# A change to a kernel

A Trainium2 kernel in raw Bass. Each change is traced through the code before it is run; then its result is given, and at the end why.

## The inputs

From the reference program:

~~~python
D_MODEL = 1024
BATCH = 1
SEQ = 128
DEPTH = 2
DEC_BATCH = 1
DEC_SEQ = 512
PAST_LEN = 128
GRID_W = 64
N_BRANCH = 4
BRANCH_W = 512
POOL_WINDOWS = (2, 4, 8, 16)
POOL_GROUP = BRANCH_W // len(POOL_WINDOWS)
NAT_HEADS = 8
NAT_HD = 64
NAT_WIN_R = 8
NAT_WIN_C = 16
NAT_QBLK = 16
NAT_KBLK = 2 * NAT_WIN_C
CONV_W = 31
DIFF_HEADS = 4
DIFF_HD = 64
POOL_IN = BRANCH_W
NAT_IN = 3 * NAT_HEADS * NAT_HD
CONV_IN = 2 * BRANCH_W
DIFF_IN = 2 * (DIFF_HEADS * 2 * DIFF_HD) + DIFF_HEADS * 2 * DIFF_HD
IN_COLS = POOL_IN + NAT_IN + CONV_IN + DIFF_IN
PEER_HEADS = 8
PEER_NKEYS = 128
PEER_N = PEER_NKEYS * PEER_NKEYS
PEER_DK = 256
PEER_TOPK = 16
PEER_CHUNK = 128
QBLOCK = 128
ROPE_BASE = 10000.0
EPS = 1e-6
NEG_INF = -1e30
kernel_name = 'hybrid_diffusion_pool_nat_conv_diff_peer_step'
F32 = jnp.float32
~~~

The reference program's inputs, by name, type and shape:

~~~text
x_prompt: float32 [1, 128, 1024]
x_sample: float32 [1, 512, 1024]
cache_nat_k: float32 [1, 2, 128, 8, 64]
cache_nat_v: float32 [1, 2, 128, 8, 64]
cache_diff_k: float32 [1, 2, 128, 4, 2, 64]
cache_diff_v: float32 [1, 2, 128, 4, 128]
c: float32 [1, 1024]
c_ctx: float32 [1024]
w_ada: float32 [2, 1024, 6144]
b_ada: float32 [2, 6144]
norm1_g: float32 [2, 1024]
norm2_g: float32 [2, 1024]
w_in: float32 [2, 1024, 4608]
pool_w: float32 [2, 4, 128, 128]
pool_scale: float32 [2, 512]
nat_q_g: float32 [2, 64]
nat_k_g: float32 [2, 64]
nat_rel_bias: float32 [2, 8, 15, 31]
conv_w: float32 [2, 31, 512]
conv_b: float32 [2, 512]
conv_ln_g: float32 [2, 512]
conv_ln_b: float32 [2, 512]
diff_q_g: float32 [2, 64]
diff_k_g: float32 [2, 64]
diff_lambda_p: float32 [2, 4, 64]
diff_subln_g: float32 [2, 128]
w_branch: float32 [2, 4, 512, 1024]
w_gate: float32 [2, 1024, 4096]
b_gate: float32 [2, 4096]
w_out: float32 [2, 1024, 1024]
peer_w_query: float32 [2, 1024, 2048]
peer_sub_keys: float32 [2, 8, 2, 128, 128]
peer_u: float32 [2, 16384, 1024]
peer_v: float32 [2, 16384, 1024]
~~~

## The kernel

This version passes the check below. Parts that the changes do not touch are left out, as marked.

~~~python
import itertools
from contextlib import ExitStack
import concourse.bass as bass
import numpy as np
from concourse import mybir
F32 = mybir.dt.float32
U32 = mybir.dt.uint32
ALU = mybir.AluOpType
ACT = mybir.ActivationFunctionType
AX_X = mybir.AxisListType.X
ds = bass.ds
P = 128
D = 1024
KD = D // P
SEQ, LAT, PAST = 128, 512, 128
# ... lines 16 to 19 left out
EPS = 1e-6
NEG_INF = -1e30
GRID_W, ROWS = 64, 8
NJ, QB, KB = 4, 16, 32
WIN_C, WIN_R = 16, 8
COL0 = [min(max(j * QB - WIN_C // 2, 0), GRID_W - KB) for j in range(NJ)]
CONV_W = 31
POOL_WINDOWS = (2, 4, 8, 16)
PAD = 16
BW = 512
HEADS, NKEYS, TOPK = 8, 128, 16
NEXP = NKEYS * NKEYS
LOWEST = -3.0e38
PAIRS = HEADS * TOPK
GH = HEADS // 2
# ... lines 35 to 41 stand in the diff
    if _l + 1 < DEPTH:
        PASSES += [("A", _l + 1, 0, NADA)]
    PASSES += [("B", _l, C_MERGE, NCH), ("C", _l, C_OUT, NCH)]
ORDER = [(_s, _l, _c) for _s, _l, _lo, _hi in PASSES for _c in range(_lo, _hi)]
PLACE = {_k: _q for _q, _k in enumerate(ORDER)}
NPOS = len(ORDER)
def chunk_at(s, l, c):
    if s == "L":
        s = "F" if c < C_MERGE else "B"
    return PLACE[s, l, c]
def stored_at(q):
    s, l, c = ORDER[q]
    return NADA * l + c if s == "A" else NADA * DEPTH + NCH * l + c
S_PSC, S_CW, S_CB, S_LG, S_LB, S_SUB, S_BG = 0, 4, 128, 132, 136, 140, 141
NSMALL = 173
QK = [(b, t) for b in ("dq", "dk", "nq", "nk") for t in range(NL)]
LNM_AT, LNV_AT = 6, 11
JOBS = [("diff", h, t) for h in range(4) for t in range(NL)]
JOBS += [("nat", h, j) for h in range(8) for j in range(NL)]
NJOBS = len(JOBS)
NDIFF = 4 * NL
MAPS = [2 if kind == "diff" else 1 for kind, _, _ in JOBS]
MAP0 = [sum(MAPS[:n]) for n in range(NJOBS)]
# ... lines 65 to 74 stand in the diff
PJOBS = [("diff", h) for h in range(4)] + [("nat", h) for h in range(8)]
PMAPS = [2 if kind == "diff" else 1 for kind, _ in PJOBS]
PMAP0 = [sum(PMAPS[:n]) for n in range(len(PJOBS))]
NPJ, NPM = len(PJOBS), sum(PMAPS)
PJOB_AT = {K_ATT + (2 * j if j < 4 else j + 4): j for j in range(NPJ)}
def row_bank(l, n):
    return 1 + 2 * (n % 2) if l else (1, 6, 7)[n]
def gather_of(k):
    return PAIRS + 24 * k // 10
H_SUMS, H_NORM, H_QUERY, H_HN, HSTEPS = 9, 10, 13, 30, 32
HC = 2 * P
def norm_at(t):
    return 24 + 32 * t
ROUTE_FROM = gather_of(PSTEPS - 1) + 4
def half_of(k):
    return 2 + 36 * k // 10
UNIT, ENDS, TURN = {}, {}, {}
_held, _turns = [0] * 8, {"L": 0, "C": 0, "P": 0, "E": 0}
def unit(s, l, u, bank, c=None):
    UNIT[s, l, u] = (bank, _held[bank])
    _held[bank] += 1
    if c is None:
        TURN[s, l, u] = _turns[s]
        _turns[s] += 1
    else:
        ENDS[s, l, u] = chunk_at(s, l, c)
def with_norm(units):
    out = []
    for n, u in enumerate(units):
        out.append(u)
        out += ["lnm"] * (n == LNM_AT) + ["lnv"] * (n == LNV_AT)
# ... lines 106 to 114 stand in the diff
    names += [(u, ends.get(u)) for u in with_norm([f"{b}{t}" for b, t in QK])]
    names += [(f"pw{g}", None) for g in range(4)] + [(f"dr{h}", None) for h in range(4)]
    names += [(f"o{d}", C_OUT + d) for d in range(KD)] + [("q0", C_QUERY)]
    for n in range(1, 16):
        names += [(f"q{n}", C_QUERY + n), (f"s{n - 1}", None)]
    names += [("s15", None)]
    for n, (u, c) in enumerate(names):
        if u == "o0":
            unit("L", l, "rms2", 6)
        unit("L", l, u, 7 if u == "rms1" and l == 0 else n % 4, c)
def second_units(l):
    names = [(f"o{d}", C_OUT + d) for d in range(KD)] + [("rms2", None), ("q0", C_QUERY)]
    for n in range(1, 16):
        names += [(f"q{n}", C_QUERY + n), (f"s{n - 1}", None)]
    names += [("s15", None)]
    for n, (u, c) in enumerate(names):
# ... lines 131 to 139 stand in the diff
        unit("P", l, u, n % 4, c)
    for k in range(K_ATT, K_MERGE):
        if k in PJOB_AT:
            j = PJOB_AT[k]
            for i in range(PMAPS[j]):
                unit("P", l, f"S{j}.{i}", i if PJOBS[j][0] == "diff" else j % 2)
        if k - 3 in PJOB_AT:
            unit("P", l, f"T{PJOB_AT[k - 3]}", 2)
        if k - 4 in PJOB_AT:
            unit("P", l, f"V{PJOB_AT[k - 4]}", 3)
        if k == K_DR:
            unit("P", l, "dr", 3)
    names = [(f"o{d}", C_OUT + d) for d in range(KD)] + [("rms2", None), ("q0", C_QUERY)]
    for n in range(1, 16):
        names += [(f"q{n}", C_QUERY + n), (f"s{n - 1}", None)]
# ... lines 155 to 208 left out
def backbone(nc, xT, cT, w, ada, small, rowg, lamrow, clay, poolw, subk, rope, edge, mask, bias, ckn, ckd,
             cvn, cvd, experts, y_prompt, y_sample, o_nk, o_nv, o_dk, o_dv):
    with ExitStack() as cx:
# ... lines 212 to 219 left out
        arena = sb("arena", [P, 28800])
# ... lines 221 to 244 left out
        def at(tensor, start, *shape):
            n = int(np.prod(shape))
            v = tensor[:, start:start + n]
            if len(shape) == 1:
                return v
            names = "abcd"[:len(shape)]
            return v.rearrange(f"p ({' '.join(names)}) -> p {' '.join(names)}", **dict(zip(names, shape)))
        PADDED = LAT + 2 * PAD
        yT = at(arena, 0, 16, LAT)
        U = at(arena, 4096, 4, PADDED)
        acc = at(arena, 4096 + 4 * PADDED, 4, LAT)
        csqv = at(arena, 4096, 4, LAT)
        xs = at(arena, 0, NL, KD, P)
        A0, B0 = 8320, 15488
        sq = at(arena, A0, NL, KD, P)
        tsq, txs, trstd = at(arena, 6144, KD, P), at(arena, 7168, KD, P), at(T, 2560, P)
        dqT, dkT, dv = at(arena, A0, 4, LAT), at(arena, A0 + 2048, 4, TOK), at(arena, A0 + 4608, 5, BW)
        nqT, nkT = at(arena, B0, 4, LAT), at(arena, B0 + 2048, 4, TOK)
        vwin, nvc = at(arena, B0 + 4608, 8, BW), at(arena, B0 + 8704, BW)
        vst = at(arena, B0 + 4608, 2, BW)
        rstd = at(T, 0, LAT)
        merged = at(arena, 20608, 2, 4096)[:, :, 0:KD * HC].rearrange("p b (k c) -> p b k c", k=KD)
        gt = at(arena, 12416, 2, LAT)
        prod = at(arena, 13440, 2, LAT)
        droots = at(arena, 14464, 4, LAT)
        sq2, xs2 = at(arena, 4096, KD, HC), at(arena, 6144, 2, KD, P)
        rstd2, qst = at(T, 512, HC), at(T, 768, 2, HC)
        sk = at(arena, 26752, 16, NKEYS)
        scores = at(arena, 0, NL, 16, NKEYS)
        rows = at(arena, A0, NS, 2 * D)
# ... lines 275 to 279 left out
        obuf = at(arena, 24704, 2, D)
# ... lines 281 to 288 left out
        lroute, proute = routing(bsb, 256), routing(arena, 26752)
# ... lines 290 to 292 left out
        psq, pxs = at(arena, 0, KD, P), at(arena, 3072, KD, P)
        pdqT, pdkT, pdv = at(arena, 0, 4, P), at(arena, 512, 4, P), at(arena, 1024, BW)
        pnqT, pnkT, pnv = at(arena, 1536, 4, P), at(arena, 2048, 4, P), at(arena, 2560, BW)
        pmerged = at(arena, 3072, KD, P)
        psq2, pxs2 = at(arena, 0, KD, P), at(arena, 1024, KD, P)
        pscores = at(arena, 24704, 16, NKEYS)
        csil32 = at(arena, 28416, KD, 32)
        mrow = [at(arena, 16512, 2, 512), at(arena, 24704, 2, 512)]
        psk = at(arena, 4096, 16, NKEYS)
        pyT = at(arena, 24704, 16, P)
        pU, pacc, pcsq = at(arena, 26752, 4, PP), at(arena, 27392, 4, P), at(arena, 26752, 4, P)
        pwork = [at(arena, 27904 + i * PP, PP) for i in range(3)]
        pgt, pprod = at(arena, 27904, 2, P), at(arena, 28160, 2, P)
        prstd = at(T, 512, P)
        psg, ppt, pqst = at(T, 640, 2, P), at(T, 640, 2, P), at(T, 640, 2, P)
        prs = at(T, 896, P)
        pqsq, pqn = at(T, 1024, 512), at(T, 1536, 2, 512)
        pprob = at(T, 1024, 2, 2, P)
        pdsq, pdroots = at(T, 1536, 512), at(T, 2048, 512)
# ... lines 312 to 318 stand in the diff
        w_done = [sem(f"w_done{i}") for i in range(RING)]
        free = [sem(f"bank_free{i}") for i in range(8)]
        turn = {s: sem(f"unit_{s}") for s in "LCPE"}
        const_in, ctab, pool_own, x_in = sem("const_in"), sem("ctab"), sem("pool_own"), sem("x_in")
        csil_zero, csil_ok, ada_ok = sem("csil_zero"), sem("csil_ok"), sem("ada_ok")
        ada_row, ada_rows, ada_cols = sem("ada_row"), sem("ada_rows"), sem("ada_cols")
        dve_own, act_own = sem("dve_own"), sem("act_own")
        p_x, p_param, p_lam, p_sq, p_root, p_h = [sem(n) for n in ("p_x", "p_param", "p_lam", "p_sq", "p_root", "p_h")]
        p_lamsum, p_lamexp, p_uzero, p_conv, p_diff = [sem(n) for n in ("p_lamsum", "p_lamexp", "p_uzero", "p_conv", "p_diff")]
        p_qsq, p_qms, p_qroot, p_qfin, p_qevac, p_state = [sem(n) for n in ("p_qsq", "p_qms", "p_qroot", "p_qfin", "p_qevac", "p_state")]
        p_cen, p_csq, p_croot, p_cnorm, p_yconv = [sem(n) for n in ("p_cen", "p_csq", "p_croot", "p_cnorm", "p_yconv")]
        p_max, p_exp, p_prob, p_pt, p_out = [sem(n) for n in ("p_max", "p_exp", "p_prob", "p_pt", "p_out")]
        p_dsq, p_droot, p_ydiff = sem("p_dsq"), sem("p_droot"), sem("p_ydiff")
        p_half, p_gate, p_br, p_merged, p_subk = [sem(n) for n in ("p_half", "p_gate", "p_br", "p_merged", "p_subk")]
        p_idx, p_top, p_gexp, p_gok = sem("p_idx"), sem("p_top"), sem("p_gexp"), sem("p_gok")
# ... lines 334 to 341 left out
        vb_out, vb_in = [sem(f"vb_out{i}") for i in range(2)], sem("vb_in")
# ... lines 343 to 353 left out
        def bank(key, cols=512):
            return ps[:, UNIT[key][0], 0:cols]
# ... lines 356 to 358 left out
        def free_of(key):
            return free[UNIT[key][0]]
# ... lines 361 to 374 left out
        def wait_unit(eng, key):
            if key in ENDS:
                eng.wait_ge(w_done[ENDS[key] % RING], ENDS[key] // RING + 1)
            else:
                eng.wait_ge(turn[key[0]], TURN[key] + 1)
        def row_of(i):
            return prow0[i % 3] if i < EARLY else prow[i % NP]
# ... lines 382 to 410 left out
        def _(gp):
# ... lines 412 to 451 left out
            def prompt_mixer(l):
# ... lines 453 to 461 left out
                yield K_RMS1
                gp.memset(pU, 0.0).then_inc(p_uzero, 1)
                yield K_RMS1
                own.link(gp.memset(at(arena, 27904, 3 * PP), 0.0))
                for g, win in enumerate(POOL_WINDOWS):
                    yield K_POOL + g
                    wait_freed(gp, ("P", l, f"pl{g}"))
                    pause(gp)
                    own.link(gp.tensor_copy(pwork[0][:, PAD:PAD + SEQ], pyT[:, g, :]))
                    yield K_POOL + g
                    for means in pool_means(*pwork, SEQ, g, win):
                        yield K_POOL + g
# ... lines 474 to 486 left out
            for l in range(DEPTH):
                gp.wait_ge(h_ready, 24 * l + KD)
                if l == 0:
                    wait_unit(gp, ("P", 0, "s15"))
                pause(gp)
                gp.memset(U, 0.0).then_inc(u_zero, 1)
                own.link(gp.memset(at(bsb, 0, 3, PADDED), 0.0))
                gp.dma_start(dkT[:, :, LAT:TOK], ckd[l]).then_inc(ctx_in, 16)
                gp.dma_start(nkT[:, :, LAT:TOK], ckn[l]).then_inc(ctx_in, 16)
                gp.dma_start(dv[:, NL, :], cvd[l]).then_inc(ctx_in, 16)
                gp.dma_start(nvc, cvn[l]).then_inc(ctx_in, 16)
                work = [at(bsb, i * PADDED, PADDED) for i in range(3)]
                for g, win in enumerate(POOL_WINDOWS):
                    wait_freed(gp, ("L", l, f"pl{g}"))
                    pause(gp)
                    own.link(gp.tensor_copy(work[0][:, PAD:PAD + LAT], yT[:, g, :]))
                    for means in pool_means(*work, LAT, g, win):
# ... lines 504 to 513 stand in the diff
                    gp.indirect_dma_start(row_of(i), None, experts,
                                          bass.IndirectOffsetOnAxis(ap=peidx[:, i:i + 1], axis=0)).then_inc(p_row0[i % 3], 16)
                gp.wait_ge(p_acc, l * PAIRS + EARLY)
                pause(gp)
                vg = vscr.rearrange("(r c) n -> r c n", c=GRID_W)
                for j in range(NJ):
                    for half in range(2):
                        for r in range(4):
                            gp.dma_start(vwin[32 * r:32 * r + 32, 2 * j + half, :],
                                         vg[4 * half + r, COL0[j]:COL0[j] + KB, :]).then_inc(vb_in, 16)
                for h in range(8):
                    if h >= 2:
                        gp.wait_ge(m_ready, l * NMAPS + MAP0[NDIFF + NL * (h - 1)])
                    pause(gp)
                    bh = at(bsb, (h % 2) * 1024, NJ, ROWS * KB)
# ... lines 529 to 535 left out
                gp.wait_ge(p_idx, 2 * (l + 1))
# ... lines 537 to 569 left out
        def _(act):
            own = Chain(act, act_own)
            act.wait_ge(ctab, 16)
            act.wait_ge(csil_zero, 1)
            act.activation(csil32[:, :, 0:2], csil[:], ACT.Silu).then_inc(csil_ok, 1)
            def modulation_rows(l, n):
                act.wait_ge(ada_row, ADA_GROUPS * l + n + 1)
                need(act, ada_cols, ADA_GROUPS * l + n - 1)
                act.activation(mrow[l][:, n % 2, :], ps[:, row_bank(l, n), :], ACT.Copy).then_inc(ada_rows, 1)
            def prompt_mixer(l):
                def u(name):
                    return ("P", l, name)
                for k in range(PSTEPS):
                    if k == K_RMS1 + 1:
                        wait_freed(act, u("rms1"))
                        act.activation(prstd, prstd, ACT.Sqrt).then_inc(p_root, 1)
# ... lines 586 to 598 stand in the diff
                    if k in (K_DV + 3, K_NV + 3):
                        name, dst, out = (u("dv"), pdv, o_dv) if k == K_DV + 3 else (u("nv"), pnv, o_nv)
                        wait_unit(act, name)
                        need(act, p_state, 64 * l)
                        act.activation(dst, bank(name), ACT.Copy).then_inc(free_of(name), 1)
                        wait_freed(act, name)
                        pause(act)
                        act.dma_start(out[l * P:(l + 1) * P], dst).then_inc(p_state, 16)
                    for b, name in enumerate(PQK):
                        e = K_QK + 4 * b + 3
                        if k == e:
                            wait_unit(act, u(name))
                            if b:
                                act.wait_ge(p_qms, 4 * l + b)
                            act.activation(pqsq, bank(u(name)), ACT.Square).then_inc(p_qsq, 1)
# ... lines 614 to 616 left out
                        if k == e + 3:
                            wait_unit(act, u("t" + name))
                            dst = {"dq": pdqT, "dk": pdkT, "nq": pnqT, "nk": pnkT}[name]
                            op = act.activation(dst.rearrange("p h c -> p (h c)"), bank(u("t" + name)), ACT.Copy)
                            op.then_inc(free_of(u("t" + name)), 1)
# ... lines 622 to 628 left out
                    if k == K_PW:
                        wait_unit(act, u("pw"))
                        for g in range(4):
                            op = act.activation(pyT[:, g, :], bank(u("pw"))[:, g * P:(g + 1) * P], ACT.Copy, scale=sm[:, S_PSC + g:S_PSC + g + 1])
                            if g < 3:
                                own.tick(op)
                        op.then_inc(free_of(u("pw")), 1)
# ... lines 636 to 646 left out
                    if j is not None:
# ... lines 648 to 654 left out
                        for i in range(PMAPS[j]):
                            act.wait_ge(p_exp, l * NPM + PMAP0[j] + i + 1)
                            act.sem_inc(free_of(u(f"S{j}.{i}")), 1)
                    j = PJOB_AT.get(k - 3)
                    if j is not None:
                        wait_unit(act, u(f"T{j}"))
                        act.activation(ppt[:, j % 2, :], bank(u(f"T{j}"), P), ACT.Copy).then_inc(free_of(u(f"T{j}")), 1)
                    j = PJOB_AT.get(k - 4)
                    if j is not None:
# ... lines 664 to 667 left out
                        act.activation(pyT[lo:hi, row, :], bank(u(f"V{j}"), P)[lo:hi, :], ACT.Copy).then_inc(free_of(u(f"V{j}")), 1)
# ... lines 669 to 674 left out
                    if K_MERGE <= k < K_OUT:
                        s = k - K_MERGE
                        dp, i, dd = s // 8, s % 8 // 2, s % 2
                        wait_used(act, "P", l, C_MERGE + 12 * dp + 3 * i + dd)
# ... lines 679 to 691 left out
                    if 0 <= n < 16:
# ... lines 693 to 695 left out
                        act.activation(pqst[:, n % 2, :], bank(u(f"q{n}"), P), ACT.Copy).then_inc(free_of(u(f"q{n}")), 1)
                    if k == K_HN + 1:
                        wait_unit(act, u("hnb"))
                        for i, name in enumerate(("hna", "hnb")):
                            act.activation(htok(NL)[:, i * 512:(i + 1) * 512], bank(u(name)), ACT.Copy).then_inc(free_of(u(name)), 1)
# ... lines 701 to 706 left out
            def prompt_weights(l, which):
                for i in which:
# ... lines 709 to 714 left out
                    act.activation(weight_of(i), g, ACT.Copy, scale=pgate[:, i:i + 1]).then_inc(p_w, 1)
            mixer = prompt_mixer(0)
            for _ in range(K_RMS1 + 2):
# ... lines 718 to 730 left out
                act.activation(trstd, trstd, ACT.Sqrt).then_inc(tile_root, 1)
            modulation_rows(0, 0)
            squares_at = [K_MERGE + 20 + 2 * t for t in range(NL)]
            for k in range(K_RMS1 + 2, PSTEPS):
                next(mixer)
                if k in squares_at:
                    t = squares_at.index(k)
                    if t == 0:
                        act.wait_ge(x_in, 48)
                    act.activation(sq[:, t], x_sb[:, t], ACT.Square).then_inc(sq_ready, 1)
                if k == K_FRONT + 1:
                    first_root()
                if k in (K_ADA + 11, K_ADA + 23):
                    modulation_rows(0, 1 if k == K_ADA + 11 else 2)
# ... lines 745 to 758 stand in the diff
                for t in range(NL):
                    wait_unit(act, u(f"nv{t}"))
                    if t >= 2:
                        act.wait_ge(vb_out[t % 2], 32 * l + 16)
                    act.activation(vst[:, t % 2, :], bank(u(f"nv{t}")), ACT.Copy).then_inc(free_of(u(f"nv{t}")), 1)
                    wait_freed(act, u(f"nv{t}"))
                    pause(act)
                    act.dma_start(vscr[t * P:(t + 1) * P, :], vst[:, t % 2, :]).then_inc(vb_out[t % 2], 16)
                NQ = len(QK)
                def qk_square(n):
                    b, t = QK[n]
                    wait_unit(act, u(f"{b}{t}"))
                    if n >= 2:
                        act.wait_ge(qk_ms, NQ * l + n - 1)
# ... lines 773 to 778 left out
                def qk_out(n):
# ... lines 780 to 783 left out
                    if b == "nq":
                        for r in range(2):
                            s4 = src[:, :, r * 64:(r + 1) * 64].rearrange("p h (j c) -> p h j c", c=QB)
                            d4 = dst.rearrange("p h (j c) -> p h j c", c=P)[:, :, :, (2 * t + r) * QB:(2 * t + r + 1) * QB]
                            op = act.activation(d4, s4, ACT.Copy)
                            if r == 0:
                                own.tick(op)
                    else:
                        op = act.activation(dst[:, :, t * P:(t + 1) * P], src, ACT.Copy)
# ... lines 793 to 800 left out
                def conv_silu():
                    act.wait_ge(cnorm, l + 1)
                    for c in range(4):
                        kw = dict(scale=sm[:, S_LG + c:S_LG + c + 1], bias=sm[:, S_LB + c:S_LB + c + 1])
                        op = act.activation(yT[:, 4 + c, :], acc[:, c, :], ACT.Silu, **kw)
# ... lines 806 to 824 left out
                for g in range(4):
                    wait_unit(act, u(f"pw{g}"))
                    act.activation(yT[:, g, :], bank(u(f"pw{g}")), ACT.Copy, scale=sm[:, S_PSC + g:S_PSC + g + 1]).then_inc(free_of(u(f"pw{g}")), 1)
# ... lines 828 to 835 left out
                def job_out(n):
# ... lines 837 to 839 left out
                    if kind == "diff":
                        op = act.activation(yT[:, 12 + h, t * P:(t + 1) * P], src, ACT.Copy)
                    else:
                        lo = 64 * (h % 2)
                        row = yT[lo:lo + 64, 8 + h // 2, :]
                        dst = row.rearrange("p (r c) -> p r c", c=GRID_W)[:, :, t * QB:(t + 1) * QB]
                        op = act.activation(dst, src[lo:lo + 64, :].rearrange("p (r c) -> p r c", c=QB), ACT.Copy)
                    op.then_inc(o_evac, 1)
                for n, (kind, h, t) in enumerate(JOBS):
# ... lines 849 to 853 left out
                    act.activation(at(T, 2560, TOK)[:, 0:width], src, ACT.Copy).then_inc(pt_evac, 1)
# ... lines 855 to 860 left out
                for h in range(4):
                    act.activation(at(T, h * LAT, LAT), yT[:, 12 + h, :], ACT.Square).then_inc(dsq, 1)
# ... lines 863 to 865 left out
                for s in range(32):
                    dp, i, dd = s // 8, s % 8 // 2, s % 2
                    wait_used(act, "L", l, C_MERGE + 12 * dp + 3 * i + dd)
# ... lines 869 to 879 left out
                for n in range(16):
# ... lines 881 to 883 left out
                    act.activation(qst[:, n % 2, :], bank(u(f"q{n}"), HC), ACT.Copy).then_inc(free_of(u(f"q{n}")), 1)
                    prompt_weights(l, prompt_rows_at("query", n))
                def take_norm(t):
                    key = ("E", l, f"hn{t}")
                    wait_unit(act, key)
                    act.activation(htok(t), both(key), ACT.Copy).then_inc(free_of(key), 1)
                def second_half():
                    def c(name):
                        return ("C", l, name)
                    for k in range(HSTEPS):
# ... lines 894 to 900 left out
                        if 0 <= n < 16:
# ... lines 902 to 904 left out
                            act.activation(qst[:, n % 2, :], bank(c(f"q{n}"), HC), ACT.Copy).then_inc(free_of(c(f"q{n}")), 1)
# ... lines 906 to 914 left out
                def expert_weight(t, i):
# ... lines 916 to 920 left out
                    own.link(act.activation(wcol[:, i:i + 1], gel[:, i:i + 1], ACT.Copy, scale=gate[:, t % 2, i:i + 1]))
                    if n >= ND:
                        act.wait_ge(v_done, n - ND + 1)
                    act.activation(diag[:, n % ND, :], pair[:], ACT.Copy, scale=wcol[:, i:i + 1]).then_inc(diag_ok, 1)
                def y_out(t):
                    act.wait_ge(v_done, (l * NL + t + 1) * PAIRS)
                    act.activation(htok(t), ps[:, 6:8, :].rearrange("p b c -> p (b c)"), ACT.Copy).then_inc(y_taken, 1)
                def give(t, n):
# ... lines 929 to 932 left out
                    act.activation(obuf[:, n % 2, :], both(key), ACT.Copy).then_inc(free_of(key), 1)
# ... lines 934 to 966 left out
        def _(v):
# ... lines 968 to 1062 left out
            def prompt_mixer(l):
# ... lines 1064 to 1066 left out
                def u(name):
                    return ("P", l, name)
# ... lines 1069 to 1073 left out
                def shifted(which, xs_at):
# ... lines 1075 to 1077 left out
                    op.then_inc(p_h, 1)
                for k in range(PSTEPS):
                    if k in (K_RMS1, K_RMS2):
                        name = u("rms1" if k == K_RMS1 else "rms2")
                        wait_unit(v, name)
                        v.tensor_scalar(prstd, bank(name, P), 1.0 / D, EPS, ALU.mult, ALU.add).then_inc(free_of(name), 1)
                    if k == K_RMS1 + 1:
                        inverse(1)
                        normed(pxs)
                        v.wait_ge(p_param, 64 * (l + 1))
                        v.wait_ge(p_lam, 16 * (l + 1))
                        own.link(v.tensor_tensor(plamx, plam[:, :, 0, :], plam[:, :, 1, :], ALU.mult))
                        own.link(v.tensor_reduce(lam[:, 0:2], plamx, AX_X, ALU.add))
                        v.sem_inc(p_lamsum, 1)
                        own.tick(v.tensor_scalar(rg[:, 0:64], rg[:, 0:64], 0.125, None, ALU.mult))
                        own.tick(v.tensor_scalar(rg[:, 128:192], rg[:, 128:192], 0.125, None, ALU.mult))
                        own.tick(v.tensor_scalar(S(S_BG, 32), S(S_BG, 32), 0.5, None, ALU.mult))
                        own.link(v.tensor_tensor(lam[:, 5:6], S(S_SUB), cl[:, 1:2], ALU.mult))
                    if k == K_RMS1 + 2:
                        shifted(1, pxs)
                    if k == K_RMS1 + 3:
# ... lines 1099 to 1105 stand in the diff
                        wait_unit(v, u(f"ca{c}"))
                        wait_freed(v, u(f"cb{c}"))
                        v.tensor_tensor(pU[:, c, PAD:PAD + SEQ], bank(u(f"ca{c}"), P), psg[:, c % 2, :], ALU.mult).then_inc(free_of(u(f"ca{c}")), 1)
                    if k >= K_TAPS:
                        for t, c in itertools.islice(taps, TAPS):
                            if t:
                                v.wait_ge(dve_own, tap[c])
                                own.tick(v.scalar_tensor_tensor(pacc[:, c, :], pU[:, c, 1 + t:1 + t + SEQ], S(S_CW + c * CONV_W + t), pacc[:, c, :], ALU.mult, ALU.add))
                            else:
                                wait_freed(v, u(f"ca{c}"))
                                own.tick(v.tensor_scalar(pacc[:, c, :], pU[:, c, 1:1 + SEQ], S(S_CW + c * CONV_W), S(S_CB + c), ALU.mult, ALU.add))
                            tap[c] = own.n
                            if (t, c) == (CONV_W - 1, 3):
                                assert k < K_LNM - 1
                                own.wait()
                                v.sem_inc(p_conv, 1)
                    for b, name in enumerate(PQK):
                        e = K_QK + 4 * b + 3
# ... lines 1124 to 1128 left out
                        if k == e + 1:
# ... lines 1130 to 1139 left out
                            v.tensor_tensor(qn, src, stp[:, 16 + o:24 + o].unsqueeze(2).broadcast_to([P, 8, 64]), ALU.mult).then_inc(free_of(u(name)), 1)
# ... lines 1141 to 1143 left out
                    if k == K_LNM:
                        wait_unit(v, u("lnm"))
                        v.scalar_tensor_tensor(pacc, bank(u("lnm"), P).unsqueeze(1).broadcast_to([P, 4, P]), -1.0 / BW, pacc, ALU.mult, ALU.add).then_inc(free_of(u("lnm")), 1)
                        wait_freed(v, u("lnm"))
                        v.sem_inc(p_cen, 1)
                    if k == K_LNV:
                        wait_unit(v, u("lnv"))
                        v.tensor_scalar(prs, bank(u("lnv"), P), 1.0 / BW, EPS, ALU.mult, ALU.add).then_inc(free_of(u("lnv")), 1)
# ... lines 1152 to 1174 left out
                    if k == K_DR:
                        wait_unit(v, u("dr"))
                        v.wait_ge(p_state, 64 * (l + 1))
                        v.tensor_scalar(pdroots, bank(u("dr")), 1.0 / P, EPS, ALU.mult, ALU.add).then_inc(free_of(u("dr")), 1)
# ... lines 1179 to 1183 left out
                    if K_MERGE <= k < K_OUT:
# ... lines 1185 to 1187 left out
                        if dd:
                            wait_used(v, "P", l, C_MERGE + 12 * dp + 3 * i + 2)
# ... lines 1190 to 1202 left out
                    if K_OUT <= k < K_OUT + KD:
# ... lines 1204 to 1206 left out
                        v.scalar_tensor_tensor(xp[:, d, :], bank(name, P), mod[:, l, 16 + d, 1:2], xp[:, d, :], ALU.mult, ALU.add).then_inc(free_of(name), 1)
# ... lines 1208 to 1212 left out
                    if 0 <= n < 16:
                        name = u(f"s{n}")
                        wait_unit(v, name)
                        v.tensor_copy(pscores[:, n, :], bank(name, P)).then_inc(free_of(name), 1)
                    yield
            def prompt_route(l):
                for k in range(12, 16):
                    wait_freed(v, ("P", l, f"s{k}"))
                for g in range(2):
                    yield from route(l, proute, pscores[:, 8 * g:8 * g + 8, :], peidx[:, GP * g:GP * (g + 1)], pgate[:, GP * g:GP * (g + 1)],
                                     p_idx, p_top, lambda: need(v, p_acc, l * PAIRS))
# ... lines 1224 to 1226 left out
            def prompt_dot(l, i):
# ... lines 1228 to 1234 left out
                e = row_of(i)[:, 0:D]
                d = stp[:, i:i + 1] if i < EARLY else pdots[:, i:i + 1]
                v.tensor_tensor_reduce(e, e, htok(NL), 1.0, 0.0, ALU.mult, ALU.add, d).then_inc(p_dot, 1)
            def prompt_add(l, i):
                v.wait_ge(p_w, l * PAIRS + i + 1)
                row = row_of(i)[:, D:2 * D]
# ... lines 1241 to 1250 left out
            def mean_square(name, r):
                wait_unit(v, name)
                v.tensor_scalar(r, bank(name, r.shape[1]), 1.0 / D, EPS, ALU.mult, ALU.add).then_inc(free_of(name), 1)
# ... lines 1254 to 1286 left out
            for _ in range(K_RMS1 + 2):
# ... lines 1288 to 1290 left out
            for k in range(K_RMS1 + 2, PSTEPS):
# ... lines 1292 to 1296 left out
            for l in range(DEPTH):
                S = lambda a, n=1: sm[:, a:a + n]
                def u(name):
                    return ("L", l, name)
# ... lines 1301 to 1304 left out
                def add_output(s, b, d):
# ... lines 1306 to 1308 left out
                    v.scalar_tensor_tensor(x3, tiles(bank(name, HC)), mod[:, l, 16 + d, 0:1], x3, ALU.mult, ALU.add).then_inc(free_of(name), 1)
                def take_scores(s, b, n):
                    name = (s, l, f"s{n}")
                    wait_unit(v, name)
                    v.tensor_copy(scores[:, 2 * b:2 * b + 2, n, :], tiles(bank(name, HC))).then_inc(free_of(name), 1)
# ... lines 1314 to 1318 left out
                for c in range(4):
# ... lines 1320 to 1322 left out
                    wait_freed(v, u(f"cb{c}"))
                    v.tensor_tensor(U[:, c, PAD:PAD + LAT], bank(u(f"ca{c}")), at(T, 512 + 512 * (c % 2), LAT), ALU.mult).then_inc(free_of(u(f"ca{c}")), 1)
# ... lines 1325 to 1343 left out
                def qk_norm(n):
# ... lines 1345 to 1353 left out
                    v.tensor_tensor(qn, src, st[:, 16 + o:24 + o].unsqueeze(2).broadcast_to([P, 8, 64]), ALU.mult).then_inc(free_of(name), 1)
# ... lines 1355 to 1372 left out
                def conv_centre():
                    wait_unit(v, u("lnm"))
                    v.scalar_tensor_tensor(acc, bank(u("lnm")).unsqueeze(1).broadcast_to([P, 4, LAT]), -1.0 / BW, acc, ALU.mult, ALU.add).then_inc(free_of(u("lnm")), 1)
                    wait_freed(v, u("lnm"))
                    v.sem_inc(cen_ok, 1)
                def conv_variance():
                    wait_unit(v, u("lnv"))
                    v.tensor_scalar(rs, bank(u("lnv")), 1.0 / BW, EPS, ALU.mult, ALU.add).then_inc(free_of(u("lnv")), 1)
# ... lines 1381 to 1431 left out
                for h in range(4):
                    wait_unit(v, u(f"dr{h}"))
                    v.tensor_scalar(droots[:, h, :], bank(u(f"dr{h}")), 1.0 / P, EPS, ALU.mult, ALU.add).then_inc(free_of(u(f"dr{h}")), 1)
                for h in range(4):
# ... lines 1436 to 1438 left out
                    v.scalar_tensor_tensor(yT[:, 12 + h, :], yT[:, 12 + h, :], lam[:, 5:6], r, ALU.mult, ALU.mult).then_inc(y_diff, 1)
                for s in range(32):
                    dp, i, dd = s // 8, s % 8 // 2, s % 2
                    v.wait_ge(gate_evac, 32 * l + s + 1)
                    if dd:
                        wait_used(v, "L", l, C_MERGE + 12 * dp + 3 * i + 2)
# ... lines 1445 to 1501 left out
                def add_experts(key, t):
# ... lines 1503 to 1507 left out
                    op.then_inc(free_of(key), 1)
                def dot_row(t, i):
# ... lines 1510 to 1515 left out
                    e = rows[:, n % NS, 0:D]
# ... lines 1517 to 1584 left out
        def _(pe):
# ... lines 1586 to 1610 left out
            def project(key, c, cols, src):
                s, l = key[0:2]
                wait_chunk(pe, s, l, c)
                claim(pe, key)
                for k in range(KD):
                    mm = pe.matmul(bank(key, cols), chunk_of(s, l, c)[:, k * P:(k + 1) * P], src(k), start=(k == 0), stop=(k == KD - 1))
                mm.then_inc(used(s, l, c), 1)
            def sums(key, cols, parts):
                claim(pe, key)
                for i, x in enumerate(parts):
                    mm = pe.matmul(bank(key, cols), ones[:], x, start=(i == 0), stop=(i == len(parts) - 1))
                mm.then_inc(turn[key[0]], 1)
            def turned(key, parts):
                claim(pe, key)
                for i, x in enumerate(parts):
                    mm = pe.transpose(both(key)[:, i * P:(i + 1) * P], x, ident[:])
                mm.then_inc(turn[key[0]], 1)
            def prompt_mixer(l):
                def u(name):
                    return ("P", l, name)
                def h_of(k):
                    return hp[:, k, :]
                for k in range(PSTEPS):
# ... lines 1634 to 1645 stand in the diff
                        q, c = (k - K_DV) % 4, C_V + k - K_DV
                        wait_chunk(pe, "P", l, c)
                        if q == 0:
                            claim(pe, name)
                        for kk in range(2):
                            d = 2 * q + kk
                            mm = pe.matmul(bank(name), hp[:, d, :], chunk_of("P", l, c)[:, kk * 512:(kk + 1) * 512],
                                           start=(d == 0), stop=(d == KD - 1), skip_group_check=True)
                        mm.then_inc(used("P", l, c), 1)
                    for b, name in enumerate(PQK):
                        if k == K_QK + 4 * b + 6:
                            pe.wait_ge(p_qfin, 4 * l + b + 1)
                            key = u("t" + name)
                            claim(pe, key)
# ... lines 1660 to 1701 left out
                    if K_MERGE <= k < K_OUT:
# ... lines 1703 to 1712 left out
                        c = C_MERGE + 12 * dp + 3 * i + dd
# ... lines 1714 to 1717 left out
                        c = C_MERGE + 12 * dp + 3 * i + 2
# ... lines 1719 to 1723 left out
                    if K_OUT <= k < K_OUT + KD:
                        if k == K_OUT:
                            pe.wait_ge(p_merged, l + 1)
                        project(u(f"o{k - K_OUT}"), C_OUT + k - K_OUT, P, lambda d: pmerged[:, d, :])
# ... lines 1728 to 1731 left out
                    if 0 <= n < 16:
                        if n == 0:
                            pe.wait_ge(p_h, 2 * l + 2)
                        project(u(f"q{n}"), C_QUERY + n, P, h_of)
# ... lines 1736 to 1763 left out
            for _ in range(K_RMS1 + 2):
# ... lines 1765 to 1768 left out
            for k in range(K_RMS1 + 2, PSTEPS):
# ... lines 1770 to 1776 left out
            for l in range(DEPTH):
                def u(name):
                    return ("L", l, name)
                def h_in(k):
                    return h_sb[:, 0:NL, k, :]
                def token_units(name, c0):
                    for t in range(NL):
                        key = u(f"{name}{t}")
                        claim(pe, key)
                        for q in range(4):
                            if t == 0:
                                wait_chunk(pe, "L", l, c0 + q)
                            for kk in range(2):
                                k = 2 * q + kk
                                mm = pe.matmul(bank(key), h_sb[:, t, k, :], chunk_of("L", l, c0 + q)[:, kk * 512:(kk + 1) * 512],
                                               start=(k == 0), stop=(k == KD - 1))
                            if t == NL - 1:
                                mm.then_inc(used("L", l, c0 + q), 1)
                        if t < NL - 1:
                            mm.then_inc(turn["L"], 1)
                        yield
# ... lines 1798 to 1808 stand in the diff
                NQ = len(QK)
                def qk_units():
                    for i, b in enumerate(PQK):
                        yield from token_units(b, C_QK + 4 * i)
                def qk_transpose(n):
                    pe.wait_ge(qk_fin, NQ * l + n + 1)
                    need(pe, qk_evac, NQ * l + n - 1)
                    qn = at(T, 1024 + (n % 2) * 512, 4, P)
                    for h in range(4):
                        mm = pe.transpose(ps[:, 6 + n % 2, h * P:(h + 1) * P], qn[:, h, :], ident[:])
                    mm.then_inc(qk_tr, 1)
                for n, _u in enumerate(qk_units()):
                    if n >= 2:
                        qk_transpose(n - 2)
                    if n == LNM_AT:
# ... lines 1824 to 1830 left out
                for g in range(4):
# ... lines 1832 to 1834 left out
                    pe.matmul(bank(key), pw_sb[:, g, :], yT[:, g, :], start=True, stop=True).then_inc(turn["L"], 1)
# ... lines 1836 to 1904 left out
                for s in range(32):
# ... lines 1906 to 1909 left out
                    c = C_MERGE + 12 * dp + 3 * i + dd
                    wait_chunk(pe, "L", l, c)
                    for k in range(KD):
                        mm = pe.matmul(ps[:, s % 2, :], chunk_of("L", l, c)[:, k * P:(k + 1) * P], h_in(k), start=(k == 0), stop=(k == KD - 1))
                    mm.then_inc(used("L", l, c), 1)
                    c = C_MERGE + 12 * dp + 3 * i + 2
                    wait_chunk(pe, "L", l, c)
                    for k in range(4):
                        mm = pe.matmul(ps[:, 2 + s % 2, :], chunk_of("L", l, c)[:, (dd * 4 + k) * P:(dd * 4 + k + 1) * P], yT[:, 4 * i + k, :], start=(k == 0), stop=(k == 3))
# ... lines 1919 to 1926 left out
                def query_step(s, b, n):
                    if n < 16:
# ... lines 1929 to 1932 left out
                        project((s, l, f"q{n}"), C_QUERY + n, HC, src)
# ... lines 1934 to 1942 left out
                def second_half():
                    for k in range(HSTEPS):
                        if k < KD:
                            project(("C", l, f"o{k}"), C_OUT + k, HC, lambda d: merged[:, 1, d, :])
# ... lines 1947 to 1955 left out
                for d in range(KD):
                    project(u(f"o{d}"), C_OUT + d, HC, lambda k: merged[:, 0, k, :])
# ... lines 1958 to 1986 left out
                for t in range(NL):
                    if t:
                        pe.wait_ge(y_taken, l * NL + t)
                    for i in range(PAIRS):
                        n = (l * NL + t) * PAIRS + i
                        pe.wait_ge(diag_ok, n + 1)
                        for half in range(2):
                            for g in range(2):
                                tok = slice(64 * g, 64 * g + 64)
                                mm = pe.matmul(ps[64 * half:64 * half + 64, 6 + g, :], diag[tok, n % ND, :], rows[tok, n % NS, D + half * 512:D + (half + 1) * 512],
# ... lines 1997 to 2018 left out
def _col_chunks(m):
    n = m.shape[1] // P
    return m.reshape(KD, P, n, P).transpose(2, 1, 0, 3).reshape(n, P, 1024)
def _row_chunks(m):
    n = m.shape[1] // 512
    return m.reshape(4, 2, P, n, 512).transpose(3, 0, 2, 1, 4).reshape(4 * n, P, 1024)
def _chans(v):
    return v.reshape(-1, P).T
def kernel(**inputs):
    import concourse.bacc as bacc
    from concourse.bass_utils import run_bass_kernel_spmd
    a = {k: np.asarray(x) for k, x in inputs.items()}
    order = (0, 2, 1, 3)
    stream, small, rowg, lamrow = [a["w_ada"][l].reshape(KD, P, 3, 2, 1024).transpose(2, 0, 3, 1, 4).reshape(NADA, P, 1024) for l in range(DEPTH)], [], [], []
    for l in range(DEPTH):
# ... lines 2034 to 2042 stand in the diff
        wb = a["w_branch"][l].reshape(4, 4, P, 4, 2, P)
        for dp in range(4):
            for i in order:
                parts += [wg[8 * i + 2 * dp:8 * i + 2 * dp + 2], wb[i, :, :, dp].transpose(1, 2, 0, 3).reshape(1, P, 1024)]
        parts += [_col_chunks(a["w_out"][l]), _col_chunks(a["peer_w_query"][l])]
        stream.append(np.concatenate(parts))
        small.append(np.concatenate([
            _chans(a["pool_scale"][l]),
            a["conv_w"][l].reshape(CONV_W, 4, P).transpose(2, 1, 0).reshape(P, 4 * CONV_W),
            _chans(a["conv_b"][l]), _chans(a["conv_ln_g"][l]), _chans(a["conv_ln_b"][l]), _chans(a["diff_subln_g"][l]),
            _chans(a["b_gate"][l].reshape(4, D)[list(order)]),
        ], axis=1))
        rowg.append(np.broadcast_to(np.concatenate([a[n][l] for n in ("nat_q_g", "nat_k_g", "diff_q_g", "diff_k_g")]), (P, 256)))
        lamrow.append(np.broadcast_to(a["diff_lambda_p"][l].reshape(256), (P, 256)))
    lam_init = [0.8 - 0.6 * float(np.exp(-0.3 * l)) for l in range(DEPTH)]
# ... lines 2058 to 2087 left out
    arrays = {
# ... lines 2089 to 2098 left out
        "experts": np.concatenate([a["peer_u"].reshape(-1, D), a["peer_v"].reshape(-1, D)], axis=1),
    }
    arrays = {k: np.ascontiguousarray(v) for k, v in arrays.items()}
    outs = {"y_prompt": (SEQ, D), "y_sample": (LAT, D), "o_nk": (DEPTH * SEQ, BW), "o_nv": (DEPTH * SEQ, BW),
# ... lines 2103 to 2108 left out
    return (r["y_prompt"].reshape(1, SEQ, D), r["y_sample"].reshape(1, LAT, D),
            r["o_nk"].reshape(1, DEPTH, SEQ, 8, 64), r["o_nv"].reshape(1, DEPTH, SEQ, 8, 64),
            r["o_dk"].reshape(1, DEPTH, SEQ, 4, 2, 64), r["o_dv"].reshape(1, DEPTH, SEQ, 4, 128))
~~~

## The check

Each version is built for the chip and then run in the instruction-level simulator with its race detector on. The run must end, and the outputs must be finite and agree with the reference within bounds. A version can fail by a data race, a semaphore race, a deadlock, NaN or inf, wrong values, a read of memory that it has not written, or a refusal by the build. The simulator fills memory that was never written with NaN and refuses most reads of bytes that still belong to an earlier tile. The race detector takes semaphore waits and drains, with what follows from them, as order. Queue order serves between TensorE's matmuls and transposes, except in the row-tile case below; on another engine it does not order a compute instruction's write after an earlier compute instruction's read, whatever the distance. It also counts as data races, when nothing orders them, two engines on one PSUM bank and 32-partition quadrant, reads included; two matmuls from different row tiles of one tiling mode into one bank and quadrant; and two Pool instructions in which different Q7 cores both read or both write the same 16 partitions, the cores being counted from each operand's start partition. A wait on an engine's compute instruction covers its earlier compute instructions. Most reads of SBUF or PSUM bytes last written under another tensor's name are refused, padding included.

## Change 1, to the kernel above

~~~diff
--- before.py
+++ after.py
@@ -35,7 +35,7 @@
 GP = PAIRS // 2
 RING = 6
 NADA, ADA_GROUPS = 48, 3
-C_CONV, C_POOL, C_V, C_QK, C_MERGE, C_OUT, C_QUERY, NCH = 0, 8, 12, 20, 36, 84, 92, 108
+C_POOL, C_CONV, C_V, C_QK, C_MERGE, C_OUT, C_QUERY, NCH = 0, 4, 12, 20, 36, 84, 92, 108
 PASSES = [("A", 0, 0, 16), ("P", 0, 0, C_MERGE), ("A", 0, 16, NADA), ("P", 0, C_MERGE, NCH)]
 for _l in range(DEPTH):
     PASSES += [("P", _l, 0, NCH)] * (_l > 0) + [("F", _l, 0, C_MERGE)]
@@ -65,10 +65,10 @@
 NMAPS = sum(MAPS)
 MAP_JOB = [(n, i) for n in range(NJOBS) for i in range(MAPS[n])]
 assert NJOBS == NADA
-K_RMS1, K_CONV, K_POOL, K_DV, K_NV, K_QK = 1, 4, 12, 16, 20, 24
+K_RMS1, K_POOL, K_CONV, K_DV, K_NV, K_QK = 1, 4, 8, 16, 20, 24
 K_LNM, K_PW, K_LNV, K_ATT = 42, 43, 44, 46
 K_DR, K_MERGE, K_OUT, K_RMS2, K_QUERY, K_HN, PSTEPS = 59, 66, 98, 107, 110, 127, 129
-K_TAPS, TAPS = K_POOL, 5
+K_TAPS, TAPS = K_DV, 5
 K_ADA = K_QK + 16
 K_FRONT = K_QUERY + 2
 PQK = ("dq", "dk", "nq", "nk")
@@ -106,9 +106,9 @@
     return out
 def latent_units(l):
     names = [("rms1", None)] * (l == 0)
+    names += [(f"pl{g}", C_POOL + g) for g in range(4)]
     for c in range(4):
         names += [(f"cb{c}", C_CONV + 2 * c), (f"ca{c}", C_CONV + 2 * c + 1)]
-    names += [(f"pl{g}", C_POOL + g) for g in range(4)]
     for i, b in enumerate(("dv", "nv")):
         names += [(f"{b}{t}", C_V + 4 * i + 3 if t == NL - 1 else None) for t in range(NL)]
     ends = {f"{b}{NL - 1}": C_QK + 4 * i + 3 for i, b in enumerate(PQK)}
@@ -131,9 +131,9 @@
         unit("C", l, u, n % 4, c)
 def prompt_units(l):
     names = [("rms1", None)]
+    names += [(f"pl{g}", C_POOL + g) for g in range(4)]
     for c in range(4):
         names += [(f"cb{c}", C_CONV + 2 * c), (f"ca{c}", C_CONV + 2 * c + 1)]
-    names += [(f"pl{g}", C_POOL + g) for g in range(4)]
     names += [("dv", C_V + 3), ("nv", C_V + 7), ("dq", C_QK + 3), ("dk", C_QK + 7), ("tdq", None), ("nq", C_QK + 11),
               ("tdk", None), ("nk", C_QK + 15), ("tnq", None), ("tnk", None), ("lnm", None), ("pw", None), ("lnv", None)]
     for n, (u, c) in enumerate(names):
@@ -312,7 +312,7 @@
         plam = at(T, 1024, 2, 2, 64)
         plamx = at(T, 1280, 2, 64)
         prow = [at(arena, a, 2 * D) for a in (16512, 18560, 10368, 14464)]
-        prow0 = [at(arena, a, 2 * D) for a in (20096, 22144, 24704)]
+        prow0 = [at(arena, a, 2 * D) for a in (22144, 24704, 20096)]
         yacc0, yacc = at(arena, 27392, D), at(arena, 22656, D)
         pdots, pgel, pwcol = at(T, 2048, PAIRS), at(T, 2176, PAIRS), at(T, 2304, PAIRS)
         w_load = [sem(f"w_load{i}") for i in range(RING)]
@@ -504,10 +504,11 @@
                         pass
                     gp.tensor_tensor(yT[:, g, :], means[:, PAD:PAD + LAT], work[0][:, PAD:PAD + LAT], ALU.subtract).then_inc(pool_d, 1)
                     gp.wait_ge(pool_d, 4 * l + g + 1)
-                for i in range(2):
-                    gp.wait_ge(vb_out[i], 32 * (l + 1))
                 gp.wait_ge(p_idx, 2 * l + 1)
                 for i in range(EARLY):
+                    if i == 2:
+                        for h in range(2):
+                            gp.wait_ge(vb_out[h], 32 * (l + 1))
                     if i >= 3:
                         gp.wait_ge(p_acc, l * PAIRS + i - 2)
                     pause(gp)
@@ -586,13 +587,13 @@
                     if k == K_RMS1 + 2:
                         act.wait_ge(p_lamsum, l + 1)
                         act.activation(lam[:, 2:4], lam[:, 0:2], ACT.Exp).then_inc(p_lamexp, 1)
-                    if K_CONV <= k < K_POOL and (k - K_CONV) % 2 == 0:
+                    if K_CONV <= k < K_DV and (k - K_CONV) % 2 == 0:
                         c = (k - K_CONV) // 2
                         wait_unit(act, u(f"cb{c}"))
                         if c >= 2:
                             wait_freed(act, u(f"ca{c - 2}"))
                         act.activation(psg[:, c % 2, :], bank(u(f"cb{c}"), P), ACT.Sigmoid).then_inc(free_of(u(f"cb{c}")), 1)
-                    if K_POOL <= k < K_DV:
+                    if K_POOL <= k < K_CONV:
                         name = u(f"pl{k - K_POOL}")
                         wait_unit(act, name)
                         act.activation(pyT[:, k - K_POOL, :], bank(name, P), ACT.Copy).then_inc(free_of(name), 1)
@@ -745,14 +746,14 @@
             for l in range(DEPTH):
                 def u(name):
                     return ("L", l, name)
+                for g in range(4):
+                    wait_unit(act, u(f"pl{g}"))
+                    act.activation(yT[:, g, :], bank(u(f"pl{g}")), ACT.Copy).then_inc(free_of(u(f"pl{g}")), 1)
                 for c in range(4):
                     wait_unit(act, u(f"cb{c}"))
                     if c >= 2:
                         act.wait_ge(u_ready, 4 * l + c - 1)
                     act.activation(at(T, 512 + 512 * (c % 2), LAT), bank(u(f"cb{c}")), ACT.Sigmoid).then_inc(free_of(u(f"cb{c}")), 1)
-                for g in range(4):
-                    wait_unit(act, u(f"pl{g}"))
-                    act.activation(yT[:, g, :], bank(u(f"pl{g}")), ACT.Copy).then_inc(free_of(u(f"pl{g}")), 1)
                 for t in range(NL):
                     wait_unit(act, u(f"dv{t}"))
                     act.activation(dv[:, t, :], bank(u(f"dv{t}")), ACT.Copy).then_inc(free_of(u(f"dv{t}")), 1)
@@ -1099,7 +1100,7 @@
                         v.wait_ge(p_lamexp, l + 1)
                         own.link(v.tensor_tensor(lam[:, 4:5], lam[:, 3:4], lam[:, 2:3], ALU.subtract))
                         own.link(v.tensor_tensor(lam[:, 4:5], lam[:, 4:5], cl[:, 0:1], ALU.subtract))
-                    if K_CONV <= k < K_POOL and (k - K_CONV) % 2:
+                    if K_CONV <= k < K_DV and (k - K_CONV) % 2:
                         c = (k - K_CONV) // 2
                         if c == 0:
                             v.wait_ge(p_uzero, l + 1)
@@ -1634,12 +1635,12 @@
                     if k == K_RMS1:
                         pe.wait_ge(p_sq, 2 * l + 1)
                         sums(u("rms1"), P, [psq[:, d, :] for d in range(KD)])
-                    if K_CONV <= k < K_POOL:
-                        if k == K_CONV:
-                            pe.wait_ge(p_h, 2 * l + 1)
+                    if k == K_POOL:
+                        pe.wait_ge(p_h, 2 * l + 1)
+                    if K_CONV <= k < K_DV:
                         c = (k - K_CONV) // 2
                         project(u(f"ca{c}" if (k - K_CONV) % 2 else f"cb{c}"), C_CONV + k - K_CONV, P, h_of)
-                    if K_POOL <= k < K_DV:
+                    if K_POOL <= k < K_CONV:
                         project(u(f"pl{k - K_POOL}"), C_POOL + k - K_POOL, P, h_of)
                     if K_DV <= k < K_QK + 16:
                         name = u(("dv", "nv", *PQK)[(k - K_DV) // 4])
@@ -1798,11 +1799,11 @@
                 def h_first(k):
                     pe.wait_ge(h_ready, 24 * l + k + 1)
                     return h_in(k)
+                for g in range(4):
+                    project(u(f"pl{g}"), C_POOL + g, 512, h_in if g else h_first)
                 for c in range(4):
-                    project(u(f"cb{c}"), C_CONV + 2 * c, 512, h_in if c else h_first)
+                    project(u(f"cb{c}"), C_CONV + 2 * c, 512, h_in)
                     project(u(f"ca{c}"), C_CONV + 2 * c + 1, 512, h_in)
-                for g in range(4):
-                    project(u(f"pl{g}"), C_POOL + g, 512, h_in)
                 for i, name in enumerate(("dv", "nv")):
                     for _u in token_units(name, C_V + 4 * i):
                         pass
@@ -2034,9 +2035,9 @@
         wi = a["w_in"][l]
         parts = []
         ca, cb = _col_chunks(wi[:, 2048:2560]), _col_chunks(wi[:, 2560:3072])
+        parts.append(_col_chunks(wi[:, 0:512]))
         for c in range(4):
             parts += [cb[c:c + 1], ca[c:c + 1]]
-        parts.append(_col_chunks(wi[:, 0:512]))
         for s in (4096, 1536, 3072, 3584, 512, 1024):
             parts.append(_row_chunks(wi[:, s:s + 512]))
         wg = _col_chunks(a["w_gate"][l])
~~~

### Trace

1. The hunks in order.
- Constants: C_POOL, C_CONV become 0 and 4.
- K_POOL=4, K_CONV=8, K_TAPS=K_DV=16.
- Unit tables: pl0..3 precede cb/ca in both streams, so ENDS move.
- `prow0` becomes (22144, 24704, 20096), each 2048 words.
- Pool: the vb_out waits move from before row 0 to before row 2.
- ACT prompt: sigmoid window 8..15, pool copy window 4..7.
- ACT latent: pl copies into yT precede the sigmoids.
- DVE prompt: ca window 8..15.
- PE prompt: the p_h wait moves to K_POOL; the windows swap.
- PE latent: pl first, with `h_first` on g=0.
- Host: the pool columns are packed before the conv pairs.

2. Does the packed stream match the consumers? Host parts are now 4 pool chunks (0..3), then cb0, ca0, ..., cb3, ca3 (4..11), then row chunks from 12. PE uses `C_POOL + g`, `C_CONV + 2 * c` and `C_CONV + 2 * c + 1`. For c=3 these are 10 and 11. In the prompt, k=4 takes chunk 0, k=7 chunk 3, k=8 chunk 4 (cb0), k=15 chunk 11 (ca3). The consumption order equals the chunk order in both streams, so values and ring order hold.

3. Do the bank claims follow the new unit order? The latent list for l=1 gives pl0..pl3 banks 0..3, cb0 bank 0, ca0 bank 1, cb1 bank 2, ca1 bank 3, and cb2 bank 0 again. ACT frees pl0..3 and then the cb banks, and DVE frees the ca banks. ACT's `u_ready` wait for c=2 asks for 4l+1, produced from ca0, whose matmuls precede. No circular wait appears. For l=0 rms1 shifts the other units by one without changing their relative order.

4. Does the tap budget still fit? There are 31*4=124 taps at 5 a step, hence 25 steps. Starting at 16, the last runs at k=40. `assert k < K_LNM - 1` asks for k<41. It holds, and p_conv is given before K_LNM=42. The first taps at k=16 come after ca3 at k=15, and each t=0 waits for `wait_freed(v, u(f"ca{c}"))`.

5. Is the prompt pool copy safe eight steps earlier? pyT[0:4] is 24704..25216. At l=1 the mixer runs from `gather_of(0)` = 128, and k=4 is at 137. The second half, which reads merged[1] at 24704, has its last step at half_of(31)=2+111=113. The p_h chain at K_RMS1+2 comes before the first pl matmul, so that region closes on the printed step numbers. psg (T 640..896) is still written only after K_RMS1+2.

6. Does the earlier latent copy hit live bytes? yT[0:4] is arena 0..2048, shared with xs and pxs2. The pl0 matmul with `h_first` waits h_ready up to 24l+8, and ACT waits for that unit, so its write follows the DVE normalisations counted there. U and the Pool scratch keep their h_ready and s15 waits. The Trainium skill's overview page says the engines are independent and ordered only by semaphores; here they are.

7. Row 0 now goes to 22144..24192, without the vb_out wait. vst is `at(arena, 20096, 2, 512)`, so 20096..21120. Row 0 misses it. Row 2 at 20096 overlaps vst, and `if i == 2` puts both vb_out waits in front of it. The vst question closes there. vwin (20096..24192) is loaded only after `gp.wait_ge(p_acc, l * PAIRS + EARLY)`, so that closes as well.

8. Row 1 now goes to 24704..26752. Who still uses these bytes? `pscores = at(arena, 24704, 16, NKEYS)` is 24704..26752, exactly the same range. `prompt_route` runs g=0 on pscores[:, 0:8] (24704..25728) and then g=1 on pscores[:, 8:16] (25728..26752). The Pool queue later waits `p_idx, 2 * (l + 1)` for the second half of the indices, so p_idx counts one per group. The wait before row 0 is `gp.wait_ge(p_idx, 2 * l + 1)`: group 0 only. At value 1 DVE may still be reading, or rewriting, 25728..26752 for group 1.

9. Which other waits stood before this address in the old version? It was row 2 then, behind both vb_out waits, and behind pl3. In the old unit order pl1 and pl3 reused banks released by ca units, so Pool's `wait_freed` on pl3 implied that DVE had run its latent U products. A route placed before those products on the DVE queue was covered through that chain. vb_out gave the same: ACT's nv copies follow sigmoids that wait u_ready, and PE needed the ca banks back.

10. What remains for row 1 in the new order? Pool waits on pl0..pl3, which need PE, ACT and h_ready. These come before any cb/ca and no longer depend on DVE's U products. Then come p_idx>=1 and `pause`, and no vb_out for i=0,1. The gather is issued next. A wait covers DVE instructions up to the one that gives the count, and group 1's reads come later.

11. Could h_ready cover it? At l=1 the route starts at ROUTE_FROM = 128+307+4 = 439 of the 512 expert items of l=0, so it plausibly ends before h_ready of l=1. At l=0 the latent front is at K_FRONT=112, inside the prompt mixer. The extra Pool wait `wait_unit(gp, ("P", 0, "s15"))` exists at l=0 because h_ready=8 does not imply s15, and the route reads scores that come after s15. So at l=0 h_ready does not cover group 1. The exact place of route(0) in DVE's queue is in lines left out, as is the body of `route`.

12. Weighing. Stream order, banks, taps, vst and the moved windows close. The open place is row 1 of `prow0` at l=0: a SWDGE gather writes 24704..26752 while DVE's second routing group uses 25728..26752, and only p_idx>=1 stands between them. The detector needs an ordering, not a distance in time, so an unordered write-after-read is the expected first failure. Were the order absent in time as well, wrong expert indices would follow, but the race would be met first. The remaining doubt is whether an unseen DVE or Pool line orders it.

Verdict before the run: it fails with a data race (chance of passing: 35 in 100).

### Result

The version failed with a data race.

~~~text
RaceCondition: Single-core race (core 0)
WRITE(arena) without proper synchronization with prior op READ(arena) which is DVE instruction #429, but this WRITE is only synchronized with DVE instructions through #428. The current op is SDMA packets on SWDGE queue 0 (qPoolDynamic) engines 0,1,2,3,4,5,6,7,8,9,10,11,12,13,14,15 (#18 on engine 0).
Prior Instruction I-19138 : DVE Max out=[dt.float32@arena_set+26752:[[28800, 128], [1, 8]]] in=[dt.float32@arena_set+25728:[[28800, 128], [1, 128]]]  update:S[dve_own]++1
Current Instruction I-2012 :  PL DMACopy out=[dt.float32@arena_set+24704:[[28800, 128], [1, 2048]]] in=[dt.float32@experts_set:[[2048, 32768], [1, 2048]], dt.uint32@peidx_set+1:[[128, 128], [1, 1]], R[Pool_last_index_2010]] queue=qPoolDynamic mode=Copy oob_is_err=True cce_op=AluOpType.bypass single_packet=False ant_dge_precooked=False  update:S[p_row01]+=16
~~~

## Trying a fix

Step 8, with steps 10 and 12, found it. I-2012, reading `peidx_set+1` and raising `p_row01`, is row 1's gather at 24704. DVE #429 (I-19138) reads group 1's first 128 words at 25728; `p_idx` at 2l+1 covers only through #428. A wait for group 1's count restores order without delaying row 0.

~~~diff
--- before.py
+++ after.py
@@ -507,4 +507,6 @@
                 gp.wait_ge(p_idx, 2 * l + 1)
                 for i in range(EARLY):
+                    if i == 1:
+                        gp.wait_ge(p_idx, 2 * l + 2)
                     if i == 2:
                         for h in range(2):
~~~

Count 2l+2 covers every group 1 read and write of `pscores` that precedes its indices, so row 1 follows them; row 0 stays ahead of both waits. Pool awaits the same count later anyway. A deadlock needs DVE's second group to depend on row 1 or on work behind it on the Pool queue, which is unlikely. The larger doubt is a hidden fault: row 1 now uses 24704, shared with `mrow[1]`, and row 0 reaches 22144 without `vb_out`. Chance of passing: 80 in 100.

The patched version passed the check.

The pass confirms that group 1's count orders row 1's gather after the scores it overwrites. The patch cures the fault; the version was not run on a chip. Row 0 still goes ahead of both later waits, while row 1 gives up its overlap with group 1's routing. The forecast's doubts about `mrow[1]` and row 0 at 22144 brought no finding. That DVE's second group does not depend on row 1 or on work behind it on the Pool queue was judged without the left-out queue lines; the run ended without a deadlock.

## Why change 1 failed

A wait for a count that a compute instruction raises covers that instruction and the earlier compute instructions on that engine, and nothing later; this comes from the check's rules. Before the change, 24704 was row 2, behind both `vb_out` waits, which likely carried the order through DVE's U products. A chip would be exposed too: the Trainium skill's overview says that engines run independently and synchronise only through semaphores, so the gather can overwrite scores still to be read (not run).

The trace in hindsight. The forecast of a data race was right, and for the right place. Steps 8, 10 and 12 decided it and hold. The result settles the doubt of step 12: no unseen DVE or Pool line orders the pair. Step 8 left open whether the bytes were being read or rewritten; the message shows a read. Steps 9 and 11 rested on left-out lines for the place of the route in the DVE queue, and the choice of l=0 stays likely, since the message names no layer. The trace named no second fault, and the patched version showed none.

To carry over. When a change reorders units, drops waits before a DMA and permutes its target buffers, check for each target whether the remaining waits cover the last read and the last write of its bytes, since a count for the first of two groups leaves the second group's bytes open unless another wait covers them.
